# A change to a kernel

A Trainium2 kernel in raw Bass. Each change is traced through the code before it is run; then its result is given, and at the end why.

## The inputs

From the reference program:

~~~python
D_MODEL = 2048
BATCH = 1
SEQ = 256
DEPTH = 1
N_MEM = 256
MLA_HEADS = 16
QK_NOPE_DIM = 128
QK_ROPE_DIM = 64
V_HEAD_DIM = 128
KV_LORA_RANK = 512
QK_HEAD_DIM = QK_NOPE_DIM + QK_ROPE_DIM
SOFTMAX_SCALE = QK_HEAD_DIM ** -0.5
ROPE_THETA = 10000.0
Q_BLOCK = 128
LRU_WIDTH = D_MODEL
LRU_BLOCKS = 16
LRU_BLOCK_DIM = LRU_WIDTH // LRU_BLOCKS
LRU_CONV_WIDTH = 4
LRU_C = 8.0
X_HEADS = 4
X_HEAD_DIM = 128
D_FF = 5632
FFN_CONV_WIDTH = 3
EPS = 1e-6
Q_COLS = MLA_HEADS * QK_HEAD_DIM
IN_SIZES = (Q_COLS, KV_LORA_RANK, QK_ROPE_DIM, LRU_WIDTH, LRU_WIDTH, D_MODEL, D_MODEL)
IN_COLS = sum(IN_SIZES)
IN_SPLIT_IDX = tuple(int(v) for v in np.cumsum(IN_SIZES)[:-1])
kernel_name = "hybrid_mla_rglru_gated_merge_layer"
~~~

The reference program's inputs, by name, type and shape:

~~~text
x: float32 [1, 256, 2048]
mem: float32 [1, 256, 2048]
positions: int32 [1, 256]
g_pre_mix: float32 [1, 2048]
g_post_mix: float32 [1, 2048]
w_in: float32 [1, 2048, 11840]
g_ckv: float32 [1, 512]
w_ukv: float32 [1, 512, 4096]
w_o_mla: float32 [1, 2048, 2048]
w_conv_lru: float32 [1, 4, 2048]
b_conv_lru: float32 [1, 2048]
w_rg: float32 [1, 16, 128, 128]
b_rg: float32 [1, 16, 128]
w_ig: float32 [1, 16, 128, 128]
b_ig: float32 [1, 16, 128]
lru_lambda: float32 [1, 2048]
w_o_lru: float32 [1, 2048, 2048]
w_out: float32 [1, 2048, 2048]
g_pre_x: float32 [1, 2048]
g_post_x: float32 [1, 2048]
g_mem: float32 [1, 2048]
w_cq: float32 [1, 2048, 512]
w_ck: float32 [1, 2048, 512]
w_cv: float32 [1, 2048, 512]
w_co: float32 [1, 512, 2048]
g_pre_ffn: float32 [1, 2048]
g_post_ffn: float32 [1, 2048]
w_up: float32 [1, 2048, 11264]
w_fconv: float32 [1, 3, 11264]
b_fconv: float32 [1, 11264]
w_down: float32 [1, 5632, 2048]
~~~

## The kernel

This version passes the check below. Parts that the changes do not touch are left out, as marked.

~~~python
from contextlib import ExitStack
import concourse.bass as bass
from concourse import mybir
F32 = mybir.dt.float32
F32R = mybir.dt.float32r
I32 = mybir.dt.int32
ALU = mybir.AluOpType
ACT = mybir.ActivationFunctionType
AX = mybir.AxisListType.X
P = 128
D = 2048
T = 256
KT = D // P
HEADS, NOPE, ROPE = 16, 128, 64
QH = NOPE + ROPE
RANK = 512
RT = RANK // P
# ... lines 18 to 20 left out
GROUPS = [(0, 16), (16, 16), (32, 12)]
EPS = 1e-6
SLOTS = 4
LEAD = 2
OFF_CKV = HEADS * QH
OFF_LX = OFF_CKV + RANK + ROPE
OFF_LY = OFF_LX + D
OFF_GM = OFF_LY + D
OFF_GL = OFF_GM + D
RES_AT = {(0, 1): (0, 2), (0, 2): (2, 5), (0, 3): (5, 8), (1, 0): (8, 11), (1, 1): (11, 14), (1, 2): (14, 16)}
TWO_PI = (6.28125, 0.0019350051879882812, 3.019916050561733e-07)
# ... lines 32 to 37 stand in the diff
G_PRE_MIX, G_POST_MIX, G_PRE_X, G_POST_X, G_MEM, G_PRE_FFN, G_POST_FFN, B_CONV = range(0, 128, 16)
W_CONV, B_RG, B_IG, LAM, G_CKV = 128, 192, 208, 224, 240
W_F, B_F = 256, 640
class Phase:
    def __init__(self, after, trips, ends):
        self.trips, self.ends, self.n = trips, ends, len(ends)
        self.p0 = after.p_end if after else 0
        self.t0 = after.t_end if after else 0
        self.g0 = after.g_end if after else 0
        self.used, self.done, g = [], [], 0
        for e in ends:
            self.done += [g + j + 1 for j in range(e)]
            g += max(e, 1)
            self.used.append(g)
        self.steps, self.tiles = g, sum(ends)
        self.p_end = self.p0 + self.n * trips
        self.t_end = self.t0 + self.tiles * trips
        self.g_end = self.g0 + self.steps * trips
        assert self.n % SLOTS == 0
    def p(self, i, c):
        return i * self.n + self.p0 + c
    def t(self, i, j):
        return i * self.tiles + self.t0 + j
    def g(self, i, off):
        return i * self.steps + self.g0 + off
    def landed(self, i, c):
        return i * (16 * self.n // SLOTS) + 16 * ((self.p0 + c) // SLOTS + 1)
class Tally:
    def __init__(self, eng, sem):
        self.eng, self.sem, self.n, self.off = eng, sem, 0, 0
    def mark(self, ins):
        ins.then_inc(self.sem, 1)
        self.n += 1
        return ins
    def now(self):
        return self.off + self.n
    def wait(self):
        self.eng.wait_ge(self.sem, self.now())
    def link(self, ins):
        self.mark(ins)
        self.wait()
PH_A = Phase(None, 1, [0] * 7 + [5])
PH_Q0 = Phase(PH_A, 1, [0, 0, 0, 3])
PH_UKV = Phase(PH_Q0, 2, [4] * 4)
PH_Q = Phase(PH_UKV, HEADS // 2 - 1, [0, 0, 0, 3])
PH_GM = Phase(PH_Q, 4, [0, 2, 0, 2])
PH_OM = Phase(PH_GM, 4, [0, 2, 0, 2])
PH_LRU = Phase(PH_OM, 8, [0, 2, 0, 2])
PH_OL = Phase(PH_LRU, 8, [0, 2, 0, 2])
PH_WO = Phase(PH_OL, 4, [0, 2, 0, 2])
PH_CK = Phase(PH_WO, 1, [0, 2, 0, 2])
PH_CV = Phase(PH_CK, 1, [0, 2, 0, 2])
PH_CQ = Phase(PH_CV, 1, [0, 2, 0, 2])
PH_CO = Phase(PH_CQ, 1, [4] * 4)
# ... lines 92 to 98 stand in the diff
    def w3(ap):
        return ap.rearrange("(k p) c -> p k c", p=P)
    w_in, w_ukv, w_om, w_ol, w_out = (w3(a[n][0]) for n in ("w_in", "w_ukv", "w_o_mla", "w_o_lru", "w_out"))
    w_ck, w_cv, w_cq, w_co = (w3(a[n][0]) for n in ("w_ck", "w_cv", "w_cq", "w_co"))
    w_up, w_dn = w3(a["w_up"][0]), w3(a["w_down"][0])
    w_rg = a["w_rg"][0].rearrange("b i j -> i b j")
# ... lines 105 to 107 left out
    out_tok = out[0].rearrange("(m p) d -> p m d", p=P)
    with ExitStack() as ctx:
        def sb(name, shape, dt=F32):
            return ctx.enter_context(nc.sbuf_tensor(name, shape, dt))
        def sem(name):
            return ctx.enter_context(nc.semaphore(name))
        raw = sb("raw", [P, SLOTS, 2048])
        wsp = sb("wsp", [P, SLOTS, 2, 2048], F32R)
        hsp = sb("hsp", [P, KT, 2 * T], F32R)
        asp = sb("asp", [P, KT, 2 * T], F32R)
        big_a = sb("big_a", [P, KT, T])
        big_b = sb("big_b", [P, KT, T])
        scr = sb("scr", [P, 4096])
        cr = sb("cr", [P, 4, T])
        par = sb("par", [P, 6 * P])
        ident = sb("ident", [P, P])
# ... lines 124 to 127 left out
        invf = sb("invf", [P, 1])
        cur = sb("cur", [P, 512])
        st = sb("st", [P, 96])
        ps = ctx.enter_context(nc.psum_tensor("ps", [P, 8, 512], F32))
        def s(c, n=1):
            return scr[:, c * T:(c + n) * T]
# ... lines 134 to 139 stand in the diff
        RV, RS = s(8), s(9)
        SQ = [s(10 + j) for j in range(4)]
        PR = [scr[:, 384 * e:384 * e + 384] for e in range(2)]
        PT = [scr[:, 2048 + 384 * e:2048 + 384 * e + 384] for e in range(2)]
        QRAW, QROPE, ROTT = s(11), s(12), s(13)
        QN = [s(14), s(15)]
        VC = scr[:, 768:1280].rearrange("p (m e d) -> p m e d", m=2, e=2)
        KC = [cur[:, e * T:(e + 1) * T] for e in range(2)]
        GW = cur[:, :].rearrange("p (g e j) -> p g e j", g=2, e=2)
        XR, XC, RG, IG = ([s(n), s(n + 1)] for n in (0, 2, 4, 6))
        TH, SQT, RC, YY = ([s(n), s(n + 1)] for n in (8, 10, 12, 14))
        OL_O, OL_G = [s(0), s(1)], [s(2), s(3)]
        CVT = scr[:, 0:4 * T].rearrange("p (m d) -> p m d", m=2)
        CKT = [s(12 + j) for j in range(4)]
        ACC, ACS = s(4), [s(5), s(6)]
        RT0, RR = s(10), s(11)
        CQ = [big_a[:, j, :] for j in range(XH)]
        XP = [big_a[:, n:n + 2, :] for n in (4, 6, 8, 10)]
        XPT = [big_a[:, n:n + 2, :] for n in (12, 14, 0, 2)]
        UR, UC = [s(0), s(1), s(4), s(5)], [s(2), s(3), s(6), s(7)]
        HID = [s(12), s(13)]
        landed = [sem(f"landed{n}") for n in range(SLOTS)]
        hi_done, lo_done, gemm_step = sem("hi_done"), sem("lo_done"), sem("gemm_step")
        cross_done, tile_out = sem("cross_done"), sem("tile_out")
        dve_self, pool_self = sem("dve_self"), sem("pool_self")
        x_in = [sem("x_in0"), sem("x_in1")]
        par_in, pos_in, gate_w_in, mem_in, x2_in = (
            sem(n) for n in ("par_in", "pos_in", "gate_w_in", "mem_in", "x2_in"))
        out_stored = sem("out_stored")
        consts_made, prow_zero, mask_made = sem("consts_made"), sem("prow_zero"), sem("mask_made")
        lam_exp, kv_cur = sem("lam_exp"), sem("kv_cur")
        par_turned, par_ready = sem("par_turned"), sem("par_ready")
        x_sq, x_scaled, x_turned, x_hi, x_lo = (sem(n) for n in ("x_sq", "x_scaled", "x_turned", "x_hi", "x_lo"))
        ckv_sq, ckv_sum, ckv_norm, ckv_hi, ckv_lo = (
            sem(n) for n in ("ckv_sq", "ckv_sum", "ckv_norm", "ckv_hi", "ckv_lo"))
        var_ready, root_ready = sem("var_ready"), sem("root_ready")
        angle_ready, table_ready = sem("angle_ready"), sem("table_ready")
        rot_done, roped = sem("rot_done"), sem("roped")
        scores_done, neg_max, exps_done, sums_inv, probs_ready, probs_turned, probs_copied, pv_done, o_hi, o_lo = (
            sem(n) for n in ("scores_done", "neg_max", "exps_done", "sums_inv", "probs_ready", "probs_turned",
                             "probs_copied", "pv_done", "o_hi", "o_lo"))
        gate_done = sem("gate_done")
        conv_done, gates_mm, gates_act, lru_t, lru_root, lru_a, lru_scan, y_act, hrg, hrg_hi, hrg_lo = (
            sem(n) for n in ("conv_done", "gates_mm", "gates_act", "lru_t", "lru_root", "lru_a", "lru_scan",
                             "y_act", "hrg", "hrg_hi", "hrg_lo"))
        lru_rc = sem("lru_rc")
        olg_sig, merged_out, m_hi, m_lo = sem("olg_sig"), sem("merged_out"), sem("m_hi"), sem("m_lo")
        mem_sq, mem_scaled, mem_turned, mem_hi, mem_lo = (
            sem(n) for n in ("mem_sq", "mem_scaled", "mem_turned", "mem_hi", "mem_lo"))
        ysq_done, norm_sum, rms_ready = sem("ysq_done"), sem("norm_sum"), sem("rms_ready")
        y_scaled, xt_turned, res_out, sq_made, res_hi, res_lo = (
# ... lines 191 to 197 stand in the diff
        def col(base, m):
            return par[:, bass.ds(m + base, 1)]
        def piece_size(ph, c):
            if ph is PH_A:
                return 2 * (RANK + ROPE) if c < ph.n else 8 * QH
            if ph is PH_Q0 and c < ph.n:
# ... lines 204 to 206 left out
        def rounds(eng, ph, body, first_apart=False, last_apart=False):
            first, n = int(first_apart), ph.trips - last_apart
            if first_apart:
                body(0)
            if n - first == 1:
                body(first)
            else:
                with eng.Fori(first, n) as i:
                    body(i)
            if last_apart:
                body(ph.trips - 1)
        @block.sync
        def _(sp):
            def piece(ph, i, c, k, cols, src):
                if not isinstance(i, int) or ph.p(i, c) >= SLOTS:
                    sp.wait_ge(lo_done, ph.p(i, c) - SLOTS + 1)
                slot = (ph.p0 + c) % SLOTS
                dst = raw[:, slot, 0:k * cols].rearrange("p (k c) -> p k c", k=k)
                sp.dma_start(dst, src).then_inc(landed[slot], 16)
# ... lines 226 to 245 left out
            for tile, at, name in rows:
                src = a[name]
# ... lines 248 to 251 left out
                if name == "w_conv_lru":
                    src = src[0].rearrange("k (r c) -> (k r) c", c=P)
                elif name in ("b_rg", "b_ig"):
                    src = src[0]
                else:
                    src = src[0].rearrange("(r c) -> r c", c=P)
# ... lines 258 to 281 left out
            rounds(sp, PH_OL, o_lru)
            plain(PH_WO, w_out)
            plain(PH_CK, w_ck)
            plain(PH_CV, w_cv)
            plain(PH_CQ, w_cq)
            for c in range(4):
                piece(PH_CO, 0, c, 4, 512, w_co[:, :, c * 512:(c + 1) * 512])
            for (f0, fn), up, dn in zip(GROUPS, PH_UP, PH_DN):
                def up_cols(i):
# ... lines 291 to 305 stand in the diff
            def enter(ph, banks):
                need = max([last_in[b] + 1 for n, b in enumerate(banks)
                            if b in last_in and last_in[b] > ph.t0 + n - len(banks)] or [0])
                if need:
                    pe.wait_ge(tile_out, need)
                for n, b in enumerate(banks):
                    last_in[b] = ph.t_end - len(banks) + n
            def claim(ph, i, j, back=4):
                if not isinstance(i, int) or ph.t(i, j) >= back:
                    pe.wait_ge(tile_out, ph.t(i, j) + 1 - back)
            def arrive(ph, i, c):
                pe.wait_ge(lo_done, ph.p(i, c) + 1)
            def feature_tile(ph, i, c, j, bank, slot, lhs, k0, kn, src, first, last, note):
                for k in range(kn):
                    x = src[:, k0 + k, :]
                    f, l = first and k == 0, last and k == kn - 1
                    parts = [1, 0] if l and not f else [0, 1]
                    for n, part in enumerate(parts):
                        w = T if part else 2 * T
                        mm = pe.matmul(ps[:, bank, 0:w], lhs(part, k), x[:, 0:w], start=(f and part == 0),
                                       stop=(l and n == 1))
                if note:
                    mm.then_inc(gemm_step, 1)
            def token_tile(ph, bank, m, rhs, k0, kn, src, first, last, note):
                for k in range(kn):
                    f, l = first and k == 0, last and k == kn - 1
                    parts = [1, 0] if l and not f else [0, 1]
                    for n, part in enumerate(parts):
# ... lines 334 to 338 left out
                        mm = pe.matmul(o, x, r, start=(f and part == 0), stop=(l and n == 1))
# ... lines 340 to 355 left out
            def wide_unit(ph, i, u, src, between=None, ready=None):
                for c in (2 * u, 2 * u + 1):
                    wide_piece(ph, i, c, src, ready, paced=ready is not None)
                    if between:
                        between(c)
# ... lines 361 to 368 left out
            for n in range(6):
                mm = pe.transpose(ps[:, 4 + n // 4, (n % 4) * P:(n % 4 + 1) * P], PROW[:, n, :], ident[:, :])
                mm.then_inc(par_turned, 1)
            def turn(src_tok, k, bank, col, done):
                for m in range(2):
                    mm = pe.transpose(ps[:, bank, col + m * P:col + (m + 1) * P], src_tok[:, m, k * P:(k + 1) * P], ident[:, :])
# ... lines 375 to 379 left out
            for c in range(8):
                arrive(PH_A, 0, c)
                slot = c % SLOTS
                wv = [wsp[:, slot, part, 0:2 * (RANK + ROPE)].rearrange("p (k c) -> p k c", k=2) for part in range(2)]
                for k in range(2):
                    pe.wait_ge(x_lo, 2 * c + k + 1)
                for j in range(5):
                    if c == 0:
                        pe.wait_ge(x_lo, 2 * j + 2)
                    for k in range(2):
                        def lhs(part, _, k=k, j=j):
                            at = min(j * P, RANK + ROPE - P)
# ... lines 392 to 403 left out
            def ckv_stats():
                pe.wait_ge(ckv_sq, RT)
                for j in range(RT):
                    mm = pe.matmul(ps[:, 5, 0:T], ones[:, :], SQ[j], start=(j == 0), stop=(j == RT - 1))
# ... lines 408 to 417 left out
            def ukv(i):
                for c in range(4):
                    arrive(PH_UKV, i, c)
                    wv = [wsp[:, c, part, :].rearrange("p (k e c) -> p k e c", k=RT, e=2) for part in range(2)]
# ... lines 422 to 434 left out
            def attention(u, between):
# ... lines 436 to 444 left out
                for e in range(2):
                    rope = slice(64 * e, 64 * e + 64)
                    for q in range(2):
# ... lines 448 to 450 left out
                        mm = pe.matmul(o, QROPE[rope, q * P:(q + 1) * P], KR[rope, 0:kn], start=False, stop=True)
                    mm.then_inc(scores_done, 1)
                between(2)
                for e in range(2):
                    pe.wait_ge(probs_ready, u * 4 + 2 * e + 2)
                    for b in range(3):
                        mm = pe.transpose(ps[:, 5 + 2 * e, b * P:(b + 1) * P], PR[e][:, b * P:(b + 1) * P], ident[:, :])
                    mm.then_inc(probs_turned, 1)
                between(3)
                for e in range(2):
# ... lines 461 to 463 left out
                    mm = pe.matmul(o[:, P:2 * P], VC[:, 1, e, :], PT[e][:, 2 * P:3 * P], start=False, stop=True)
# ... lines 465 to 480 left out
            def lru(i):
                def gates(c):
# ... lines 483 to 485 left out
                    for e in range(2):
# ... lines 487 to 489 left out
                        for g in range(2):
                            mm = pe.matmul(ps[:, 4 + e, g * T:(g + 1) * T], GW[:, g, e, :], XC[e], start=True, stop=True)
# ... lines 492 to 517 left out
            def norm(count):
                pe.wait_ge(ysq_done, count)
                pe.matmul(ps[:, 4, 0:T], ones[:, :], ACC, start=True, stop=True).then_inc(norm_sum, 1)
# ... lines 521 to 555 left out
            def x_scores(h):
# ... lines 557 to 559 left out
                for q in range(2):
                    mm = pe.matmul(ps[:, 4 + h, q * T:(q + 1) * T], CQ[h][:, q * P:(q + 1) * P], CKT[h],
                                   start=True, stop=True)
                mm.then_inc(scores_done, 1)
            def x_turn(h):
                pe.wait_ge(probs_ready, 32 + 2 * (h + 1))
                for m in range(2):
                    for q in range(2):
                        mm = pe.transpose(ps[:, h, m * T + q * P:m * T + (q + 1) * P],
                                          XP[h][:, q, m * P:(m + 1) * P], ident[:, :])
                mm.then_inc(probs_turned, 1)
            def x_pv(h):
                pe.wait_ge(probs_copied, HEADS + h + 1)
                for m in range(2):
                    mm = pe.matmul(ps[:, 4 + h, 0:T], CVT[:, m, h * P:(h + 1) * P], XPT[h][:, m, :],
                                   start=(m == 0), stop=(m == 1))
                mm.then_inc(pv_done, 1)
# ... lines 577 to 584 left out
            enter(PH_CO, [0, 1, 2, 3])
            pe.wait_ge(o_lo, HEADS // 2 + XH)
            for c in range(4):
                arrive(PH_CO, 0, c)
                for j in range(4):
                    claim(PH_CO, 0, 4 * c + j)
                    feature_tile(PH_CO, 0, c, 4 * c + j, j, c, lambda part, k: wtile(c, part, 4, k, j * P),
                                 0, XH, asp, True, True, True)
# ... lines 593 to 640 stand in the diff
            def root(n, out_, in_, scale=1.0):
                act.wait_ge(var_ready, n)
                act.activation(out_, in_, ACT.Sqrt, scale=scale).then_inc(root_ready, 1)
            def hi(ph, i, c):
                p0 = ph.p0 + c
                if isinstance(i, int) and ph.p(i, c) >= PIECES:
                    return
                if c >= SLOTS and c - SLOTS < ph.n:
                    act.wait_ge(gemm_step, ph.g(i, ph.used[c - SLOTS]))
                elif not isinstance(i, int) or ph.g(i, 0) > 0:
                    act.wait_ge(gemm_step, ph.g(i, 0))
                act.wait_ge(landed[p0 % SLOTS], ph.landed(i, c))
                n = piece_size(ph, c)
                act.activation(wsp[:, p0 % SLOTS, 0, 0:n], raw[:, p0 % SLOTS, 0:n], ACT.Copy).then_inc(hi_done, 1)
            def cross(ph, i, j, slot=None, bank=None, scaled=None):
                slot = j % 4 if slot is None else slot
                bank = j % 4 if bank is None else bank
                act.wait_ge(gemm_step, ph.g(i, ph.done[j]))
                if not isinstance(i, int) or ph.t(i, j) >= 3:
                    act.wait_ge(tile_out, ph.t(i, j) - 2)
                if scaled is not None:
                    act.wait_ge(up_ready, scaled)
                act.activation(cr[:, slot, :], ps[:, bank, T:2 * T], ACT.Copy).then_inc(cross_done, 1)
# ... lines 664 to 712 left out
            def attention(u, ph, i, between):
                hi(ph, i, 2)
                hi(ph, i, 3)
                for e in range(2):
                    act.wait_ge(neg_max, u * 2 + e + 1)
                    for q in range(2):
                        n = 2 * e + q
                        blk = PR[e][:, P * q:P * q + P * (q + 1)]
                        act.activation(blk, blk, ACT.Exp, bias=st[:, 12 + n:13 + n],
                                       accum_out=st[:, 16 + n:17 + n]).then_inc(exps_done, 1)
# ... lines 723 to 804 left out
            def o_lru(i):
                first, last = (isinstance(i, int) and i == n for n in (0, PH_OL.trips - 1))
# ... lines 807 to 873 left out
            def x_copy(h):
                act.wait_ge(probs_turned, HEADS + h + 1)
                act.activation(XPT[h], ps[:, h, :].rearrange("p (m t) -> p m t", m=2), ACT.Copy).then_inc(probs_copied, 1)
            def co_hi(h):
                act.wait_ge(pv_done, HEADS // 2 + h + 1)
                act.activation(asp[:, h, 0:T], ps[:, 4 + h, 0:T], ACT.Copy).then_inc(o_hi, 1)
# ... lines 880 to 888 left out
            def co_square(t):
                act.wait_ge(tile_out, PH_CO.t(0, t) + 1)
                square(KT + t, big_a[:, t, :])
            for c in range(4):
                hi(PH_CO, 0, c + LEAD)
                for j in range(4):
                    cross(PH_CO, 0, 4 * c + j)
                    if 4 * c + j >= 2:
                        co_square(4 * c + j - 2)
            co_square(KT - 2)
            co_square(KT - 1)
            root(6, RS, RV)
            for k in range(KT):
                residual(k, G_PRE_FFN, KT)
            for n, ((f0, fn), up, dn) in enumerate(zip(GROUPS, PH_UP, PH_DN)):
                def up_round(i, first=False, split=False):
                    def bias(v):
                        for e in range(2):
                            act.wait_ge(up_ready, i * 4 + 2 * f0 + 2 * v + e + 1)
                            m = i * 2 + f0 + e + v * FT
                            act.activation(UC[2 * v + e], UR[2 * v + e], ACT.Identity, scale=col(W_F + 2 * P, m),
                                           bias=col(B_F, m)).then_inc(up_bias, 1)
                    if not split:
                        hi(up, i, 2)
                        hi(up, i, 3)
                    if first:
                        for k in range(KT // 2):
                            square(2 * KT + k, big_b[:, k, :])
                        hi(up, i, 4)
                        for k in range(KT // 2, KT):
                            square(2 * KT + k, big_b[:, k, :])
                    def pair(v):
                        for j in (2 * v, 2 * v + 1):
                            cross(up, i, j, scaled=None if first else i * 4 + 2 * f0 + j - 3)
                    pair(0)
                    if first:
                        hi(up, i, 5)
                        pair(1)
                        root(7, RS, RV)
                        hi(up, i, 6)
                        hi(up, i, 7)
                    bias(0)
                    if not first:
                        hi(up, i, 4)
                    for e in range(2):
                        act.wait_ge(up_conv, i * 4 + 2 * f0 + e + 1)
                        act.activation(UC[e], UC[e], ACT.Gelu_apprx_tanh).then_inc(gelu_done, 1)
                    if not first:
                        hi(up, i, 5)
                        pair(1)
                    bias(1)
                    for e in range(2):
                        act.wait_ge(hid_out, i * 2 + f0 + e + 1)
                        act.activation(asp[:, bass.ds(i * 2 + e, 1), 0:T].rearrange("p a t -> p (a t)"), HID[e],
                                       ACT.Copy).then_inc(hid_hi, 1)
# ... lines 944 to 949 stand in the diff
                    rounds(act, up, up_round)
# ... lines 951 to 963 stand in the diff
            def lo(ph, i, c):
                p0 = ph.p0 + c
                if isinstance(i, int) and ph.p(i, c) >= PIECES:
                    return
                dve.wait_ge(hi_done, ph.p(i, c) + 1)
                n, slot = piece_size(ph, c), p0 % SLOTS
                dve.tensor_tensor(wsp[:, slot, 1, 0:n], raw[:, slot, 0:n], wsp[:, slot, 0, 0:n].bitcast(F32),
                                  ALU.subtract).then_inc(lo_done, 1)
            def add(ph, i, j, dst, slot=None, bank=None):
                slot = j % 4 if slot is None else slot
                bank = j % 4 if bank is None else bank
                dve.wait_ge(cross_done, ph.t(i, j) + 1)
                return dve.tensor_tensor(dst, ps[:, bank, 0:T], cr[:, slot, :], ALU.add)
            def tile_at(buf, m):
                return buf[:, bass.ds(m, 1), :].rearrange("p a t -> p (a t)")
            def small_rms(n, src_sem, count):
                dve.wait_ge(src_sem, count)
                dve.tensor_scalar(st[:, 2:4], st[:, 0:2], 1.0 / D, EPS, ALU.mult, ALU.add).then_inc(var_ready, 1)
                dve.wait_ge(root_ready, n)
                newton(st[:, 2:4], st[:, 4:6], st[:, 6:8], st[:, 26:28])
            def newton(v, root_, r0, r):
                own.link(dve.reciprocal(r0, root_))
                own.link(dve.tensor_tensor(r, r0, r0, ALU.mult))
                own.link(dve.tensor_tensor(r, r, v, ALU.mult))
                own.link(dve.tensor_scalar(r, r, -0.5, 1.5, ALU.mult, ALU.add))
                ins = dve.tensor_tensor(r, r, r0, ALU.mult)
                ins.then_inc(rms_ready, 1)
                rms_n[0] += 1
                dve.wait_ge(rms_ready, rms_n[0])
            rms_n = [0]
            def rms(n, sum_sem, count, bank, width):
                dve.wait_ge(sum_sem, count)
                dve.tensor_scalar(RV, ps[:, bank, 0:T], 1.0 / width, EPS, ALU.mult, ALU.add).then_inc(var_ready, 1)
                dve.wait_ge(root_ready, n)
                newton(RV, RS, RT0, RR)
# ... lines 999 to 1042 left out
            for to in (0, 64):
                ins = dve.tensor_tensor(KRAW[to:to + 64, :], ps[64:P, 4, 0:T], cr[64:P, 3, :], ALU.add)
# ... lines 1045 to 1064 left out
            def q_out(ph, i):
                low, high = slice(0, 64), slice(64, P)
                moves = {1: [(low, QRAW, low), (high, QN[1], low)],
                         2: [(low, QN[1], high), (high, QRAW, high)]}
                for n, b in enumerate(Q_ORDER):
                    dve.wait_ge(cross_done, ph.t(i, n) + 1)
                    if b == 0:
                        ins = dve.tensor_tensor(QN[0], ps[:, b, 0:T], cr[:, n, :], ALU.add)
                    else:
                        for src, dst, to in moves[b]:
                            ins = dve.tensor_tensor(dst[to, :], ps[src, b, 0:T], cr[src, n, :], ALU.add)
# ... lines 1076 to 1142 left out
            def lru(i):
# ... lines 1144 to 1153 left out
                for d in (1, 2, 3):
                    for e in range(2):
                        dve.wait_ge(dve_self, own.now() - 1 + (e if d == 3 else 0))
                        ins = dve.scalar_tensor_tensor(out=XC[e][:, d:T], in0=XR[e][:, 0:T - d],
# ... lines 1158 to 1288 left out
            for n, ((f0, fn), up, dn) in enumerate(zip(GROUPS, PH_UP, PH_DN)):
                n0 = own.n
                def up_round(i, first=False, split=False):
# ... lines 1292 to 1294 left out
                    def unit(v):
# ... lines 1296 to 1298 left out
                        for e in range(2):
                            m = i * 2 + f0 + e + v * FT
                            dve.wait_ge(up_bias, i * 4 + 2 * f0 + 2 * v + e + 1)
                            buf, src = UC[2 * v + e], UR[2 * v + e]
                            own.mark(dve.scalar_tensor_tensor(out=buf[:, 1:T], in0=src[:, 0:T - 1], scalar=col(W_F + P, m),
                                                              in1=buf[:, 1:T], op0=ALU.mult, op1=ALU.add))
                        for e in range(2):
                            m = i * 2 + f0 + e + v * FT
                            dve.wait_ge(dve_self, own.now() - 1 + e)
                            buf, src = UC[2 * v + e], UR[2 * v + e]
# ... lines 1309 to 1333 left out
                    for e in range(2):
                        dve.wait_ge(hid_hi, i * 2 + f0 + e + 1)
                        m = asp[:, bass.ds(i * 2 + e, 1), :].rearrange("p a t -> p (a t)")
                        dve.tensor_tensor(m[:, T:2 * T], HID[e], m[:, 0:T].bitcast(F32), ALU.subtract).then_inc(hid_lo, 1)
                    assert own.n == base[0] + 4
                base = [own.n]
                if n == 0:
                    up_round(0, first=True)
                    up_round(1, split=True)
                    with dve.Fori(2, up.trips) as i:
                        up_round(i)
# ... lines 1345 to 1373 stand in the diff
            pool.memset(scr[:, 0:6 * P], 0.0).then_inc(prow_zero, 1)
            own.mark(pool.memset(ident[:, :], 0.0))
            own.mark(pool.memset(rotm[:, :], 0.0))
            own.link(pool.memset(mask[:, :], 0.0))
            pool.memset(ones[:, :], 1.0).then_inc(consts_made, 1)
            pool.affine_select(out=ident[:, :], in_=ident[:, :], compare_op=ALU.not_equal, fill=1.0, base=0,
# ... lines 1380 to 1390 left out
            def attention(u):
                if not isinstance(u, int):
                    pool.wait_ge(pv_done, u)
                pool.tensor_copy(cur[:, :].rearrange("p (e t) -> p e t", e=2), big_a[:, bass.ds(u * 2, 2), :]).then_inc(kv_cur, 1)
                pool.tensor_copy(scr[:, 768:1280].rearrange("p (m d) -> p m d", m=2), b_tok[:, :, bass.ds(u * T, T)]).then_inc(kv_cur, 1)
# ... lines 1396 to 1439 left out
            def add_square(tile_done, y, count, e):
                pool.wait_ge(tile_out, tile_done + 1)
                own.link(pool.tensor_tensor(ACS[e], y, y, ALU.mult))
                if not isinstance(count, int) or count:
                    pool.wait_ge(ysq_done, count)
                pool.tensor_tensor(ACC, ACC, ACS[e], ALU.add).then_inc(ysq_done, 1)
# ... lines 1446 to 1458 left out
            def scale_tiles(buf, n_rms, tiles=range(KT)):
                pool.wait_ge(rms_ready, n_rms)
                for k in tiles:
                    pool.tensor_tensor(buf[:, k, :], buf[:, k, :], RR, ALU.mult).then_inc(y_scaled, 1)
            def new_sum(count):
                pool.wait_ge(norm_sum, count)
# ... lines 1465 to 1473 left out
            scale_tiles(big_a, 6)
            for n in range(KT):
                add_made(2 * KT + n)
            for (f0, fn), up in zip(GROUPS, PH_UP):
                def up_round(i):
                    for e in range(2):
                        done = i * 2 + f0 + e
                        pool.wait_ge(gelu_done, done + 1)
                        pool.wait_ge(up_conv, i * 4 + 2 * f0 + 2 + e + 1)
                        if not isinstance(i, int) or f0:
# ... lines 1484 to 1499 stand in the diff
def kernel(**inputs):
    import numpy as np
    import concourse.bacc as bacc
    from concourse.bass_utils import run_bass_kernel_spmd
    nc = bacc.Bacc("TRN2", target_bir_lowering=False, num_devices=1, dynamic_dma_scratch_size=1024)
    arrays = {name: np.ascontiguousarray(inputs[name]) for name in NAMES}
# ... lines 1506 to 1509 left out
    out = nc.dram_tensor("out", (1, T, D), F32, kind="ExternalOutput").ap()
# ... lines 1511 to 1513 left out
~~~

## The check

Each version is built for the chip and then run in the instruction-level simulator with its race detector on. The run must end, and the outputs must be finite and agree with the reference within bounds. A version can fail by a data race, a semaphore race, a deadlock, NaN or inf, wrong values, a read of memory that it has not written, or a refusal by the build. The simulator fills memory that was never written with NaN and refuses most reads of bytes that still belong to an earlier tile.

## Change 1, to the kernel above

~~~diff
--- before.py
+++ after.py
@@ -32,6 +32,7 @@
 MAGIC = 12582912.0
 PI = 3.141592653589793
 SCALE = QH ** -0.5
+TERMS = [(0, 0), (1, 0), (0, 1)]
 XSCALE = 128 ** -0.5
 Q_ORDER = [1, 2, 0]
 NEG = -1e30
@@ -92,7 +93,7 @@
 PH_UP, PH_DN, _last = [], [], PH_CO
 for _first, _count in GROUPS:
     PH_UP.append(Phase(_last, _count // 2, [0, 2, 0, 2]))
-    PH_DN.append(Phase(PH_UP[-1], KT // 4, [1] * 4))
+    PH_DN.append(Phase(PH_UP[-1], _count // 4, [0] * 4))
     _last = PH_DN[-1]
 PIECES = _last.p_end
 def build(nc, a, out):
@@ -134,6 +135,9 @@
         a_tok = big_a[:, :, :].rearrange("p (m k) t -> p m (k t)", m=2)
         b_tok = big_b[:, :, :].rearrange("p (m k) t -> p m (k t)", m=2)
         out_sb = raw[:, 0:2, :]
+        x3_tok, y_tok = a_tok, b_tok
+        g_row, sq_junk = raw[:, 2, :], raw[:, 3, :]
+        yg = scr[:, :].rearrange("p (m d) -> p m d", m=2)
         PROW = scr[:, 0:6 * P].rearrange("p (t c) -> p t c", c=P)
         CKV = [s(j) for j in range(RT)]
         KRAW, KR, COS, SIN = s(4), s(5), s(6), s(7)
@@ -191,7 +195,9 @@
             sem(n) for n in ("y_scaled", "xt_turned", "res_out", "sq_made", "res_hi", "res_lo"))
         up_ready, up_bias, up_conv, gelu_done, hid_out, hid_hi, hid_lo = (
             sem(n) for n in ("up_ready", "up_bias", "up_conv", "gelu_done", "hid_out", "hid_hi", "hid_lo"))
-        fin_turned, fin_copied = sem("fin_turned"), sem("fin_copied")
+        x3_turned, x3_copied = sem("x3_turned"), sem("x3_copied")
+        dn_done, y_out, g_in = sem("dn_done"), sem("y_out"), sem("g_in")
+        fin_sq, fin_out = sem("fin_sq"), sem("fin_out")
         def xst(h, n):
             at = 64 + 8 * h + 2 * n
             return st[:, at:at + 2]
@@ -291,15 +297,18 @@
                     for c in range(4):
                         wide(up, i, c, w_up, i * T + f0 * P + (0 if c < 2 else DFF))
                 rounds(sp, up, up_cols)
-                def dn_cols(i):
+                def dn_rows(i):
                     for c in range(4):
-                        piece(dn, i, c, fn, P, w_dn[:, f0:f0 + fn, bass.ds(i * 512 + c * P, P)])
-                rounds(sp, dn, dn_cols)
-            for kq in range(4):
-                sp.wait_ge(fin_copied, 2 * kq + 2)
-                cols = slice(kq * 512, (kq + 1) * 512)
-                sp.dma_start(out_tok[:, :, cols], out_sb[:, :, cols]).then_inc(out_stored, 16)
-            sp.wait_ge(out_stored, 64)
+                        piece(dn, i, c, 1, D, w_dn[:, bass.ds(i * 4 + f0 + c, 1), :])
+                rounds(sp, dn, dn_rows)
+            sp.wait_ge(lo_done, PIECES)
+            sp.dma_start(g_row, a["g_post_ffn"].to_broadcast([P, D])).then_inc(g_in, 16)
+            for m in range(2):
+                for b in range(4):
+                    sp.wait_ge(fin_out, 4 * m + b + 1)
+                    cols = slice(b * 512, (b + 1) * 512)
+                    sp.dma_start(out_tok[:, m, cols], out_sb[:, m, cols]).then_inc(out_stored, 16)
+            sp.wait_ge(out_stored, 128)
         @block.tensor
         def _(pe):
             last_in = {}
@@ -593,48 +602,73 @@
             norm(3 * KT)
             for n, ((f0, fn), up, dn) in enumerate(zip(GROUPS, PH_UP, PH_DN)):
                 enter(up, [0, 1, 2, 3])
-                def up_round(i, first=False):
+                if n:
+                    pe.wait_ge(y_out, 8 * n - 4)
+                def turn_x3(kq):
+                    for m in range(2):
+                        if kq >= 2:
+                            pe.wait_ge(x3_copied, 2 * kq - 4 + m + 1)
+                        for k in range(4 * kq, 4 * kq + 4):
+                            mm = pe.transpose(ps[:, 4 + (2 * kq + m) % 4, (k % 4) * P:(k % 4 + 1) * P],
+                                              big_b[:, k, m * P:(m + 1) * P], ident[:, :])
+                        mm.then_inc(x3_turned, 1)
+                def up_round(i, first=False, second=False):
                     def x2_sum(c):
                         if c == 3:
                             norm(4 * KT)
                     def x2_ready(k):
                         pe.wait_ge(res_lo, KT + k + 1)
-                    wide_unit(up, i, 0, hsp, ready=x2_ready if first else None)
-                    wide_unit(up, i, 1, hsp, between=x2_sum if first else None)
+                    if second:
+                        pe.wait_ge(res_out, 2 * KT)
+                        pe.wait_ge(rms_ready, 7)
+                    wide_unit(up, i, 0, hsp, between=turn_x3 if second else None, ready=x2_ready if first else None)
+                    wide_unit(up, i, 1, hsp, between=turn_x3 if second else x2_sum if first else None)
                 if n == 0:
-                    up_round(0, True)
-                    with pe.Fori(1, up.trips) as i:
+                    up_round(0, first=True)
+                    up_round(1, second=True)
+                    with pe.Fori(2, up.trips) as i:
                         up_round(i)
                 else:
                     rounds(pe, up, up_round)
-                enter(dn, [0, 1, 2, 3])
-                def dn_part(i, c, ks):
+                def dn_mm(c, k, m, b, first, last):
+                    for t, (part, low) in enumerate(TERMS):
+                        x = asp[:, k, low * T + m * P:low * T + (m + 1) * P]
+                        mm = pe.matmul(ps[:, 4 * m + b, :], x, wsp[:, c, part, b * 512:(b + 1) * 512],
+                                       start=(first and t == 0), stop=(last and t == 2))
+                    return mm
+                pe.wait_ge(y_out, 8 * n)
+                for k in range(fn - 4):
+                    i, c = k // 4, k % 4
                     arrive(dn, i, c)
-                    if ks[0] == 0:
-                        claim(dn, i, c)
-                    for k in ks:
-                        wv = [wsp[:, c, part, 0:fn * P].rearrange("p (k c) -> p k c", k=fn) for part in range(2)]
-                        feature_tile(dn, i, c, c, c, c, lambda part, _, k=k: wv[part][:, k, :], k, 1, asp, k == 0,
-                                     k == fn - 1, k == fn - 1)
-                def dn_round(i):
-                    if isinstance(i, int):
-                        pe.wait_ge(hid_lo, f0 + fn - 2)
-                        for c in range(2):
-                            dn_part(i, c, range(fn - 2))
-                        pe.wait_ge(hid_lo, f0 + fn)
-                        for c in range(2):
-                            dn_part(i, c, range(fn - 2, fn))
-                    for c in range(2 if isinstance(i, int) else 0, 4):
-                        dn_part(i, c, range(fn))
-                rounds(pe, dn, dn_round, first_apart=True)
-            norm(5 * KT)
-            for kq in range(4):
-                pe.wait_ge(res_out, 2 * KT + 4 * kq + 4)
-                for m in range(2):
-                    for k in range(4 * kq, 4 * kq + 4):
-                        mm = pe.transpose(ps[:, 2 * kq + m, (k % 4) * P:(k % 4 + 1) * P],
-                                          big_b[:, k, m * P:(m + 1) * P], ident[:, :])
-                    mm.then_inc(fin_turned, 1)
+                    pe.wait_ge(hid_lo, f0 + k + 1)
+                    for m in (1, 0):
+                        if k == 0 and m == 0:
+                            pe.wait_ge(tile_out, up.t_end)
+                        for b in range(4):
+                            mm = dn_mm(c, k, m, b, k == 0, False)
+                    mm.then_inc(gemm_step, 1)
+                i, last_ks = dn.trips - 1, range(fn - 4, fn)
+                if n < len(GROUPS) - 1:
+                    for m in range(2):
+                        for c, k in enumerate(last_ks):
+                            arrive(dn, i, c)
+                            pe.wait_ge(hid_lo, f0 + k + 1)
+                            for b in range(4):
+                                mm = dn_mm(c, k, m, b, False, c == 3)
+                                if c == 3 and b < 3:
+                                    mm.then_inc(dn_done, 1)
+                            if m == 1:
+                                mm.then_inc(gemm_step, 1)
+                            if c == 3:
+                                pe.nop().then_inc(dn_done, 1)
+                else:
+                    arrive(dn, i, 3)
+                    pe.wait_ge(hid_lo, f0 + fn)
+                    for m in range(2):
+                        for b in range(4):
+                            for c, k in enumerate(last_ks):
+                                mm = dn_mm(c, k, m, b, False, c == 3)
+                            mm.then_inc(dn_done, 1)
         @block.scalar
         def _(act):
             act.dma_start(a_tok[:, 1, :], x_tok[:, 1, :]).then_inc(x_in[1], 16)
@@ -944,6 +978,12 @@
                 if n == 0:
                     up_round(0, first=True)
                     up_round(1, split=True)
+                    act.wait_ge(res_out, 2 * KT)
+                    for kq in range(4):
+                        for m in range(2):
+                            act.wait_ge(x3_turned, 2 * kq + m + 1)
+                            act.activation(x3_tok[:, m, kq * 512:(kq + 1) * 512], ps[:, 4 + (2 * kq + m) % 4, :],
+                                           ACT.Copy).then_inc(x3_copied, 1)
                     with act.Fori(2, up.trips) as i:
                         up_round(i)
                 else:
@@ -951,13 +991,14 @@
                 def dn_round(i):
                     for c in range(4):
                         hi(dn, i, c + LEAD)
-                        cross(dn, i, c)
                 rounds(act, dn, dn_round, last_apart=(n == len(GROUPS) - 1))
-            root(8, RS, RV)
-            for kq in range(4):
-                for m in range(2):
-                    act.wait_ge(fin_turned, 2 * kq + m + 1)
-                    act.activation(out_sb[:, m, kq * 512:(kq + 1) * 512], ps[:, 2 * kq + m, :], ACT.Copy).then_inc(fin_copied, 1)
+            act.wait_ge(lo_done, PIECES)
+            for m in range(2):
+                for b in range(4):
+                    act.wait_ge(y_out, 8 * (len(GROUPS) - 1) + 4 * m + b + 1)
+                    act.activation(sq_junk[:, b * 512:(b + 1) * 512], y_tok[:, m, b * 512:(b + 1) * 512], ACT.Square,
+                                   accum_out=st[:, 40 + 4 * m + b:41 + 4 * m + b]).then_inc(fin_sq, 1)
+                root(8 + m, st[:, 4 + m:5 + m], st[:, 2 + m:3 + m])
         @block.vector
         def _(dve):
             own = Tally(dve, dve_self)
@@ -1345,29 +1386,57 @@
                 else:
                     rounds(dve, up, up_round)
                 own.n, own.off = base[0] + 4 * up.trips, 0
-                n0d = own.n
-                def dn_round(i):
-                    own.n, own.off = n0d, i * 4
+                def dn_y(m, b):
+                    dve.wait_ge(dn_done, 8 * n + 4 * m + b + 1)
+                    y, src = y_tok[:, m, b * 512:(b + 1) * 512], ps[:, 4 * m + b, :]
+                    if n == 0:
+                        dve.tensor_copy(y, src).then_inc(y_out, 1)
+                    else:
+                        dve.tensor_tensor(y, y, src, ALU.add).then_inc(y_out, 1)
+                with dve.Fori(0, dn.trips - 1) as i:
                     for c in range(4):
                         lo(dn, i, c + LEAD)
-                        y = tile_at(big_a, i * 4 + c)
-                        if n == 0:
-                            add(dn, i, c, y).then_inc(tile_out, 1)
-                        else:
-                            own.link(add(dn, i, c, cr[:, c, :]))
-                            dve.tensor_tensor(y, y, cr[:, c, :], ALU.add).then_inc(tile_out, 1)
-                rounds(dve, dn, dn_round, last_apart=(n == len(GROUPS) - 1))
-                if n:
-                    own.n = n0d + 4 * dn.trips
-                own.off = 0
-            rms(8, norm_sum, 5, 4, D)
-            for k in range(0, KT, 2):
-                own.link(dve.tensor_tensor(big_a[:, k, :], big_a[:, k, :], RR, ALU.mult))
-                for j in (k, k + 1):
-                    if j % 2:
-                        dve.wait_ge(y_scaled, 2 * KT + j // 2 + 1)
-                    dve.scalar_tensor_tensor(out=big_b[:, j, :], in0=big_a[:, j, :], scalar=par[:, G_POST_FFN + j:G_POST_FFN + j + 1],
-                                             in1=big_b[:, j, :], op0=ALU.mult, op1=ALU.add).then_inc(res_out, 1)
+                lo(dn, dn.trips - 1, 2)
+                lo(dn, dn.trips - 1, 3)
+                if n < len(GROUPS) - 1:
+                    for b in range(4):
+                        dn_y(0, b)
+                    lo(dn, dn.trips - 1, 4)
+                    lo(dn, dn.trips - 1, 5)
+                    for b in range(4):
+                        dn_y(1, b)
+            def gain(m, b):
+                cols = slice(b * 512, (b + 1) * 512)
+                dve.wait_ge(y_out, 8 * (len(GROUPS) - 1) + 4 * m + b + 1)
+                own.mark(dve.tensor_tensor(yg[:, m, cols], y_tok[:, m, cols], g_row[:, cols], ALU.mult))
+            def fin_rms(m):
+                v, root_, r0, r = (st[:, at + m:at + m + 1] for at in (2, 4, 6, 26))
+                dve.wait_ge(fin_sq, 4 * m + 4)
+                own.link(dve.tensor_reduce(st[:, 48 + m:49 + m], st[:, 40 + 4 * m:44 + 4 * m], AX, ALU.add))
+                dve.tensor_scalar(v, st[:, 48 + m:49 + m], 1.0 / D, EPS, ALU.mult, ALU.add).then_inc(var_ready, 1)
+                dve.wait_ge(root_ready, 8 + m)
+                newton(v, root_, r0, r)
+            def fin(m, b):
+                cols = slice(b * 512, (b + 1) * 512)
+                dve.scalar_tensor_tensor(out=out_sb[:, m, cols], in0=yg[:, m, cols], scalar=st[:, 26 + m:27 + m],
+                                         in1=x3_tok[:, m, cols], op0=ALU.mult, op1=ALU.add).then_inc(fin_out, 1)
+            dve.wait_ge(lo_done, PIECES)
+            dve.wait_ge(x3_copied, 8)
+            for b in range(4):
+                dn_y(0, b)
+            dve.wait_ge(g_in, 16)
+            for b in range(4):
+                gain(0, b)
+            fin_rms(0)
+            own.wait()
+            for b in range(4):
+                dn_y(1, b)
+                fin(0, b)
+                gain(1, b)
+            fin_rms(1)
+            own.wait()
+            for b in range(4):
+                fin(1, b)
         @block.gpsimd
         def _(pool):
             own = Tally(pool, pool_self)
@@ -1484,16 +1553,6 @@
                             pool.wait_ge(hid_lo, i * 2 + f0)
                         pool.tensor_tensor(HID[e], UC[e], UC[2 + e], ALU.mult).then_inc(hid_out, 1)
                 rounds(pool, up, up_round, first_apart=(f0 == 0))
-            own.link(pool.memset(ACC, 0.0))
-            n3, dn = own.n, PH_DN[-1]
-            def dn_round(i):
-                own.n, own.off = n3, i * 4
-                for j in range(4):
-                    y = big_a[:, bass.ds(i * 4 + j, 1), :].rearrange("p a t -> p (a t)")
-                    add_square(dn.t(i, j), y, i * 4 + 4 * KT + j, j % 2)
-            rounds(pool, dn, dn_round)
-            own.n, own.off = n3 + 4 * dn.trips, 0
-            scale_tiles(big_a, 8, range(1, KT, 2))
 NAMES = ["x", "mem", "positions", "g_pre_mix", "g_post_mix", "w_in", "g_ckv", "w_ukv", "w_o_mla", "w_conv_lru",
          "b_conv_lru", "w_rg", "b_rg", "w_ig", "b_ig", "lru_lambda", "w_o_lru", "w_out", "g_pre_x", "g_post_x",
          "g_mem", "w_cq", "w_ck", "w_cv", "w_co", "g_pre_ffn", "g_post_ffn", "w_up", "w_fconv", "b_fconv", "w_down"]
~~~

### Trace

1. The diff, hunk by hunk.
   - Constants: `TERMS`, three (weight part, activation part) pairs.
   - `PH_DN`: `_count // 4` trips, `[0] * 4` ends.
   - Views: `x3_tok` on big_a, `y_tok` on big_b, `g_row` and `sq_junk` on raw slots 2 and 3, `yg` on scr.
   - Semaphores: `fin_turned`, `fin_copied` go; `x3_turned`, `x3_copied`, `dn_done`, `y_out`, `g_in`, `fin_sq`, `fin_out` come.
   - sync: w_dn by rows, a gain broadcast, eight stores.
   - tensor: `turn_x3` into banks 4 to 7 during up round 1, token-major down products into all eight banks.
   - scalar: eight x3 copies after up round 1, no `cross` in down rounds, squares at the end.
   - vector: `dn_y` and a new tail.
   - gpsimd: the down-phase sum and scaling go.

2. Down phase counts. With ends `[0] * 4`, `used` is [1, 2, 3, 4], `steps` 4, `tiles` 0. Trips are 4, 4, 3. For group 0, `range(fn - 4)` gives 12 gemm_step increments and the last four rows give 4 under `m == 1`; 16 = 4 * 4. Group 2 gives 8 and no more, but `hi(dn, 2, 4)` returns through `>= PIECES`, and `hi(dn, 2, 2)` asks for `g(2, 0)`, the eighth. Counts agree.

3. Rows and shapes. `piece(dn, i, c, 1, D, ...)` lands 2048 columns in one slot; `dn_mm` uses `wsp[:, c, part, b * 512:(b + 1) * 512]`, 512 moving columns, against a 128 by 128 slice of asp. The output is one 512-word bank. `piece_size` for this phase lies partly in lines 204 to 206, which are left out.

4. Does every bank start clean in the down phase? `start=(first and t == 0)` is set once per bank at k = 0, and each bank holds one group. Banks 0 to 3 wait for `tile_out, up.t_end`; banks 4 to 7 wait for `y_out, 8 * n`. For group 0 that last wait is zero, so x3 copies have to be ordered otherwise: ACT issues the hi pieces of up round 2 and later after the copies, and PE arrives on their lo pieces. The Trainium skill calls ScalarE a strict FIFO, so that chain would hold if the copies run.

5. First uses of the x3 views. Before transposing, PE runs `pe.wait_ge(res_out, 2 * KT)` and `pe.wait_ge(rms_ready, 7)`, so big_b is final and DVE's read of bank 4 for rms 7 is finished. ACT also waits for `res_out, 2 * KT` before writing big_a, which orders it after the residual reads. No overwrite appears there.

6. Do the copies run at all? In `up_round(1, second=True)`, `wide_unit` runs `wide_piece` for c and then `between(c)`. So PE issues piece 0, turn 0, piece 1, turn 1, piece 2, turn 2, piece 3, turn 3.
   - kq = 0: banks 4 and 5, no copy wait, x3_turned 1 and 2.
   - kq = 1: banks 6 and 7, x3_turned 3 and 4.
   - kq = 2, m = 0: bank 4 again, after `pe.wait_ge(x3_copied, 2 * kq - 4 + m + 1)`, which is x3_copied >= 1.

   Thus piece 3 of up round 1 is issued only after ACT has made one copy.

7. Where does ACT make the first copy? Its order is `up_round(0, first=True)`, `up_round(1, split=True)`, then `act.wait_ge(res_out, 2 * KT)` and the copy loop. All of `up_round(1, split=True)` precedes x3_copied = 1. With first False, that body runs `pair(0)`, `bias(0)`, `hi(up, 1, 4)`, two gelus, `hi(up, 1, 5)`, `pair(1)`, `bias(1)` and the two hid copies.

   The up phase has ends `[0, 2, 0, 2]`. Following `Phase.__init__`: c = 0 leaves g = 1; c = 1 gives done 2, 3 and g = 3; c = 2 leaves g = 4; c = 3 gives done 5, 6 and g = 6. So `done` is [2, 3, 5, 6] and `used` is [1, 3, 4, 6].

8. ACT in round 1, taking up.g0 as base. `cross(up, 1, 0)` wants base + 6 + 2 and `cross(up, 1, 1)` base + 6 + 3; both come from piece 1. `hi(up, 1, 4)` and `hi(up, 1, 5)` want base + 7 and base + 9; met. `pair(1)` calls `cross(up, 1, 2)`, which runs `act.wait_ge(gemm_step, ph.g(i, ph.done[j]))`, that is base + 6 + 5 = base + 11.

   PE has given 6 in round 0 and, through piece 2 of round 1, 4 more: base + 10. The eleventh step belongs to piece 3, the second half of K for tiles 2 and 3.

9. Can piece 3 be issued some other way? PE stands in `turn_x3(2)` on x3_copied >= 1, which is earlier in its stream than piece 3. The only increment of x3_copied is `.then_inc(x3_copied, 1)` in the ACT loop, later in ACT's stream than `pair(1)`. The transposes increment x3_turned, not gemm_step. The body of `wide_piece` is in lines left out, but the counts that `Phase` fixes for tiles ending at c = 3 place the eleventh increment there, and the two-half accumulation makes it impossible earlier. The wait cycle is closed: PE on ACT's copy, ACT on PE's piece 3.

10. Does a branch skip the wait? `split=True` skips only the two leading `hi` calls; `first` is False, so `pair(1)` stands after `hi(up, i, 5)` as printed. `if kq >= 2` is a Python test that holds for kq = 2. No escape is found.

11. Remaining places, briefly. `pe.nop().then_inc(dn_done, 1)` signals bank 4m + 3 from a nop. The Trainium skill (PSUM page) states that an increment on a nop can fire while the matmul is still in flight, so `dn_y(m, 3)` is not properly ordered after that matmul. This is a possible race, in the down phase of group 0, well after up round 1.

12. The tail. `g_row` and `sq_junk` use raw slots 2 and 3 after `lo_done, PIECES`; `g_in` guards `gain`. `fin(0, b)` follows `own.wait()` and the wait on rms_ready inside `newton`. `out_stored` reaches 8 * 16 = 128. Nothing there is met before step 9.

13. Ranking. The cycle of step 9 occurs on every schedule in the second up round of the first group: two FIFO streams each wait for a later instruction of the other. The nop signal of step 11 is real by the skill's wording but lies behind it and is never reached. The forecast is a hang, PE on `x3_copied` and ACT on `gemm_step`.

Verdict before the run: it deadlocks (chance of passing: 4 in 100).

### Result

The version deadlocked.

~~~text
DeadlockException: Deadlock detected!
simulate(): machine quiescent with 50 timeline(s) still parked — deadlock:
  core 0 I-10450: parked on SemWait { wait: SyncWait { sync_type: semaphore, id: 185, ant_name: Some("up_conv"), wait_mode: sem_ge_reg, wait_value: None, wait_reg: Some("Pool_tmp_10447") }, receive_overhead_ns: 8 }
  core 0 I-10574: parked on SemWait { wait: SyncWait { sync_type: semaphore, id: 105, ant_name: Some("lo_done"), wait_mode: sem_ge_reg, wait_value: None, wait_reg: Some("SP_tmp_445") }, receive_overhead_ns: 0 }
  core 0 I-3837: parked on SemWait { wait: SyncWait { sync_type: semaphore, id: 191, ant_name: Some("x3_copied"), wait_mode: sem_ge_imm, wait_value: Some(1), wait_reg: None }, receive_overhead_ns: 29 }
~~~

## Trying a fix

Step 9 names it: I-3837 is PE parked on `x3_copied` for 1, the wait in `turn_x3(2)`. Turns 2 and 3 must follow piece 3, which ACT's `pair(1)` needs. Step 11's nop, which signals `dn_done` early, would surface next, so matmul completions replace it.

~~~diff
--- before.py
+++ after.py
@@ -623,5 +623,8 @@
                         pe.wait_ge(rms_ready, 7)
                     wide_unit(up, i, 0, hsp, between=turn_x3 if second else None, ready=x2_ready if first else None)
-                    wide_unit(up, i, 1, hsp, between=turn_x3 if second else x2_sum if first else None)
+                    wide_unit(up, i, 1, hsp, between=x2_sum if first else None)
+                    if second:
+                        turn_x3(2)
+                        turn_x3(3)
                 if n == 0:
                     up_round(0, first=True)
@@ -656,10 +659,8 @@
                             for b in range(4):
                                 mm = dn_mm(c, k, m, b, False, c == 3)
-                                if c == 3 and b < 3:
+                                if c == 3 and (m == 0 or b < 3):
                                     mm.then_inc(dn_done, 1)
                             if m == 1:
                                 mm.then_inc(gemm_step, 1)
-                            if c == 3:
-                                pe.nop().then_inc(dn_done, 1)
                 else:
                     arrive(dn, i, 3)
@@ -1388,5 +1389,8 @@
                 own.n, own.off = base[0] + 4 * up.trips, 0
                 def dn_y(m, b):
-                    dve.wait_ge(dn_done, 8 * n + 4 * m + b + 1)
+                    if n < len(GROUPS) - 1 and m == 1 and b == 3:
+                        dve.wait_ge(gemm_step, dn.g_end)
+                    else:
+                        dve.wait_ge(dn_done, 7 * n + 4 * m + b + 1)
                     y, src = y_tok[:, m, b * 512:(b + 1) * 512], ps[:, 4 * m + b, :]
                     if n == 0:
~~~

PE now issues every product of up round 1 before it waits for a copy, so ACT can finish that round and make the copies. Each of the first two groups gives seven `dn_done` counts, and its last bank is read after `gemm_step` reaches `dn.g_end`, hence `7 * n`. The risk is a second fault in the down phase or the tail, neither of which has run yet; the printed counts agree, so a pass is likely. Chance of passing: 82 in 100.

The patched version passed the check.

The run confirms that the patched version ends with accepted outputs; it was not run on a chip. The patch cures the cycle, and gives up turn 2 between pieces 2 and 3 of up round 1; turn 3 already followed piece 3 in the version that hung. "Turns 2 and 3 must follow piece 3" is false: ACT could make the first four copies before `pair(1)`. That the nop "would surface next" is untested, as no run tried its hunks apart.

## Why change 1 failed

The deciding rule comes from the code: each wait precedes, in its own stream, the only increment that frees the other. The printed messages show PE's wait on `x3_copied`; ACT's wait on `gemm_step` is read from the code. Before the change the final transposes followed all products and used eight separate banks, `2 * kq + m`, so PE waited for no copy. Each wait needs the other's later instruction on a chip too, so it would hang there (not run).

The trace in hindsight. Steps 6 to 9 decided it, and the counts of steps 7 and 8 recount correctly. Step 6 asks for too little in "only after ACT has made one copy": the m = 1 half of turn 2 also stands before piece 3 and waits for `x3_copied` >= 2, so two copies are needed. The first wait already closes the cycle.

Step 4 is false in "ACT issues the hi pieces of up round 2 and later after the copies": `hi(up, 1, 4)` and `hi(up, 1, 5)` are round 2's pieces 0 and 1 and come earlier. Its ordering still stands through later pieces.

Step 13's "two FIFO streams" is false for TensorE, whose queue the Trainium skill calls a partial reorder window; matmuls still keep program order, so the cycle holds.

Step 9 leaned on the unseen body of `wide_piece`, and step 3 on partly unseen `piece_size`.

The nop of step 11 was never reached. The patched version drops `pe.nop()`: for m = 0 the matmul itself carries `dn_done`, and for m = 1 the last bank's read waits for `gemm_step`.

To carry over. When a change puts a wait on another engine into a stream, check that the instruction that frees it does not itself stand behind a wait, direct or through further engines, for work that the new wait holds back.
